# A change to a kernel

A Trainium2 kernel in raw Bass. Each change is traced through the code before it is run; then its result is given, and at the end why.

## The inputs

From the reference program:

~~~python
D_MODEL = 1024
BATCH = 1
SEQ = 512
DEPTH = 1
D_MIX = D_MODEL
NSA_HEADS = 8
NSA_KV_GROUPS = 2
NSA_HEAD_DIM = 64
NSA_HPG = NSA_HEADS // NSA_KV_GROUPS
CMP_BLOCK = 32
CMP_STRIDE = 16
CMP_HIDDEN = 256
SLC_BLOCK = 64
SLC_TOPK = 8
WINDOW = 512
FORCE_SCORE = 1e4
GLA_HEADS = 4
GLA_DK = 64
GLA_DV = 128
GLA_GATE_RANK = 16
GLA_TAU = 16.0
GLA_CHUNK = 64
ROPE_THETA = 500000.0
ROT_DIM = NSA_HEAD_DIM // 4
D_FF = 2816
CONV_W = 3
EPS = 1e-6
Q_BLOCK = 64
NEG = -1e30
NSA_Q_W = NSA_HEADS * NSA_HEAD_DIM
NSA_KV_W = NSA_KV_GROUPS * NSA_HEAD_DIM
GLA_QK_W = GLA_HEADS * GLA_DK
GLA_V_W = GLA_HEADS * GLA_DV
IN_SPLITS = [NSA_Q_W, 6 * NSA_KV_W, 3 * NSA_HEADS, GLA_QK_W, GLA_QK_W, GLA_V_W, GLA_GATE_RANK, GLA_V_W]
D_IN = sum(IN_SPLITS)
CHUNK = 64
N_META = 16
DN_HEADS = 8
DN_DK = 128
DN_DV = 256
DN_CONV = 4
DN_QK = DN_HEADS * DN_DK
DN_V = DN_HEADS * DN_DV
SB_HEADS = 8
SB_DH = 128
SB_W = SB_HEADS * SB_DH
SB_BLOCK = 128
D_FF_2 = -(-8 * D_MODEL // (3 * 256)) * 256
def setup_inputs(seed=0):
    out = dict(first_inputs(seed))
    for name, value in second_inputs(seed + 1).items():
        if name != "x":
            out[name + "_2"] = value
    return out
def setup_inputs(seed=0):
    import zlib
    import numpy as np
    out = dict(_drawn_inputs(seed))
    spreads = {}
    factors = {'nsa_q_norm': 8.0,
     'nsa_k_norm': 8.0,
     'cmp_pos_k': 8.0,
     'conv_b': 3.583,
     'norm_mix_gain_2': 5.141,
     'dn_out_norm_gain_2': 8.0,
     'sb_q_norm_gain_2': 27.957,
     'sb_k_norm_gain_2': 26.829,
     'norm_ffn_gain_2': 14.685}
    for name, (base, spread) in spreads.items():
        noise = np.random.default_rng([zlib.crc32(name.encode()), seed]).standard_normal(out[name].shape)
        drawn = base * np.exp(spread * noise) if base else spread * noise
        out[name] = __import__('jax').numpy.asarray(drawn.astype(out[name].dtype))
    for name, factor in factors.items():
        out[name] = (out[name] * factor).astype(out[name].dtype)
    return out
~~~

## The kernel

This version passes the check below. Parts that the changes do not touch are left out, as marked.

~~~python
from contextlib import ExitStack
import numpy as np
import concourse.bass as bass
from concourse import mybir
F32 = mybir.dt.float32
F32R = mybir.dt.float32r
ACT = mybir.ActivationFunctionType
ALU = mybir.AluOpType
AX = mybir.AxisListType
ds = bass.ds
P = 128
SEQ = 512
D = 1024
KT = D // P
TT = SEQ // P
# ... lines 16 to 33 left out
def const_array():
# ... lines 35 to 61 left out
    end = np.zeros(32, np.float32)
# ... lines 63 to 67 left out
    keep = np.zeros((P, TT, NSA_G, NSA_G, 32))
# ... lines 69 to 94 left out
def param_array(v):
# ... lines 96 to 106 left out
    wg = np.zeros((P, 256), np.float32)
# ... lines 108 to 197 left out
def chunk_product(K, pe, s, bank, x_hi, x_lo, ranges, indent=0):
# ... lines 199 to 209 left out
    K.cleared = K.live
    K.stage += 1
    K.live = [K.nc.alloc_semaphore(f"{n}_{K.stage}") for n in names]
# ... lines 213 to 215 left out
def cst(K, name, rows=P):
# ... lines 217 to 219 left out
def par(K, name, rows=P):
# ... lines 221 to 227 left out
def norm_sums(K, pe, bank):
    for i, x in enumerate((K.acc[:], K.sq[:, 1])):
# ... lines 230 to 249 left out
def residual_hi(K, act, z, d, gain, ready):
    act.wait_ge(z["added"], ready)
    act.activation(K.nx_hi[:, d, META:T2], K.h[:, d], ACT.Identity, scale=gain[:, d:d + 1]).then_inc(z["nx_hi"], 1)
    if d >= 2:
        act.wait_ge(z["acc"], max(d - 2, 1))
    act.activation(K.sq[:, d % 2], K.h[:, d], ACT.Square).then_inc(z["squares"], 1)
# ... lines 256 to 259 left out
def residual_acc(K, dve, z, d):
    dve.wait_ge(z["squares"], d + 1)
    if d >= 2:
        dve.wait_ge(z["acc"], d - 1)
    dve.tensor_tensor(K.acc[:], K.sq[:, 0] if d == 1 else K.acc[:], K.sq[:, d % 2], ALU.add).then_inc(z["acc"], 1)
ACT_OWN = 14
def out_ffn(K, conv, gain_ffn, gain_next, out):
    first, up0, down0 = K.at, K.at + KT, K.at + KT + 2 * FT
    n_all = KT + 2 * FT + FT
    names = ("out_done", "added", "z", "first_tap", "convolved", "silu", "act_full", "act_hi", "act_lo", "meta_in",
             "nx_hi", "nx_lo", "squares", "acc", "sums", "mean_square", "root", "factor", "spread", "fac",
             "nx_hi_next", "nx_lo_next", "squares_next", "acc_next")
    z = named_sems(K, *names)
    zn = {n: z[n + "_next"] for n in ("nx_hi", "nx_lo", "squares", "acc")} | {"added": z["added"]}
# ... lines 274 to 277 left out
    with ExitStack() as c:
# ... lines 279 to 283 left out
        with K.nc.Block() as block:
# ... lines 285 to 293 left out
            def _(pe):
# ... lines 295 to 307 left out
                for u in range(2 * FT):
# ... lines 309 to 320 left out
                    if u == 0:
                        pe.wait_ge(z["acc"], KT - 2)
                        pe.wait_ge(z["squares"], KT)
# ... lines 324 to 378 left out
            def _(dve):
                for d in range(KT):
# ... lines 381 to 384 left out
                    if d >= 2:
                        residual_acc(K, dve, z, d - 1)
# ... lines 387 to 410 left out
                            dve.wait_ge(z["first_tap"], 2 * p + kind + 1)
                            K.dve_chain.link(dve, dve.scalar_tensor_tensor(
                                y[:, 1:SEQ], zb[:, kind, 0:SEQ - 1], w1[:, kind, p:p + 1, 1], y[:, 1:SEQ], ALU.mult, ALU.add))
                            dve.scalar_tensor_tensor(y[:, 2:SEQ], zb[:, kind, 0:SEQ - 2], w1[:, kind, p:p + 1, 0], y[:, 2:SEQ],
                                                     ALU.mult, ALU.add).then_inc(z["convolved"], 1)
                        if kind == 1:
                            dve.wait_ge(z["silu"], p + 1)
                            if conv:
                                dve.wait_ge(z["convolved"], 2 * p + 2)
                                dve.tensor_tensor(y, y, g[:, pb], ALU.mult).then_inc(z["act_full"], 1)
                            else:
                                dve.wait_ge(z["z"], 2 * p + 2)
                                if p >= 2:
                                    dve.wait_ge(z["act_lo"], p - 1)
                                dve.tensor_tensor(y, zb[:, 1], g[:, pb], ALU.mult).then_inc(z["act_full"], 1)
                        if p or kind:
                            make_lo(K, dve, s + kind)
                low_part(FT - 1)
                if gain_next is not None:
                    dve.tensor_copy(K.nx_lo[:, :, 0:META], K.meta_lo[:].bitcast(F32))
                for _, kind, i in ends:
                    if kind == 0:
                        make_lo(K, dve, down0 + i)
                    else:
                        end = FT * (i + 1)
                        if end % 8 == 0:
                            dve.wait_ge(K.s_used, down0 + end // 8)
                        else:
                            dve.wait_ge(z["out_done"], i + 1 - i // 4)
                        dve.tensor_tensor(K.h[:, i], K.ps[:, (KT + 2 * FT + i) % 4, :], K.h[:, i], ALU.add).then_inc(z["added"], 1)
                        if gain_next is not None:
                            if i >= 1:
                                residual_lo(K, dve, zn, i - 1, gain_next)
                            if i >= 2:
                                residual_acc(K, dve, zn, i - 1)
                if gain_next is not None:
                    residual_lo(K, dve, zn, KT - 1, gain_next)
    K.at += n_all
def rope(K, dve, x, cos, sin, t):
    ch = K.dve_chain
    x1, x2 = x
    dve.tensor_tensor(t[0], x1, cos, ALU.mult)
    dve.tensor_tensor(t[1], x2, sin, ALU.mult)
    dve.tensor_tensor(t[2], x2, cos, ALU.mult)
    ch.link(dve, dve.tensor_tensor(t[3], x1, sin, ALU.mult))
    dve.tensor_tensor(x1, t[0], t[1], ALU.subtract)
    ch.link(dve, dve.tensor_tensor(x2, t[2], t[3], ALU.add))
TILES = (3, 0, 1, 2)
UNITS = [(t, i) for pair in (TILES[0:2], TILES[2:4]) for i in range(NSA_H // 2) for t in pair]
N_STEPS = 2 * len(UNITS)
PV_BANK = {3: 7, 0: 6, 1: 7, 2: 6}
N_IN = 24
def first_mixers(K, R, v):
    first = K.at
    z = named_sems(
        K, "gains_in", "consts_in", "params_in", "const1_in", "meta_in", "added", "x_in_1", "x_in_2", "x_in_3",
        "nx_hi", "nx_lo", "squares", "acc", "sums", "mean_square", "root", "factor", "spread", "fac",
        "rows_done", "rows_free", "cols_free", "meta_squares", "meta_mean", "meta_root", "meta_factor",
        "meta_spread", "meta_scaled", "meta_normed", "meta_hi", "mask_made",
        "gate_x", "gate_biased", "gate_ln", "log_a", "cum", "last", "exps", "k_decayed", "k_decayed_t", "k_decayed_rows",
        "states_in", "states", "scores_t", "masked_t", "o_sums", "o_free", "o_squares", "o_summed", "o_mean", "o_root",
        "o_factor", "o_normed", "o_gated", "o_t", "gates_t", "gates_free",
        "pairs_in", *[f"w1_in_{j}" for j in range(8)], "w1_used", "blocks", "gelu", "gelu_t", "gelu_rows", "cmp_out", "cmp_mean", "cmp_root",
        "cmp_k", "cmp_kt", "cmp_kt_free", "k_mean", "k_root", "k_rows", "k_t", "k_free",
# ... lines 475 to 481 stand in the diff
    cols = R.cols.rearrange("p (f t) -> p f t", f=8)
    q, kv, gv, gout = [rows[:, i] for i in range(4)]
    glr, gk, gq = cols[0:16, 3], cols[:, 4:6], cols[:, 6:8]
    x2 = R.qT
    tb = gout.rearrange("p t c -> p (t c)").rearrange("p (a j n) -> p a j n", a=2, j=CMP_J)
    gl, glt = R.cols[:, 0:256], R.cols[:, 512:768]
    sc = R.cols[:, 0:2048].rearrange("p (t h n) -> p t h n", t=TT, h=NSA_H)
    o = R.cols[:, 2048:4096].rearrange("p (t c) -> p t c", t=TT)
# ... lines 490 to 496 stand in the diff
    hm, msq, mxn = [R.kT[:, 0, at:at + P].rearrange("p (k m) -> p k m", k=KT) for at in (0, P, 2 * P)]
    k_sq = K.sq.rearrange("p a b -> p (a b)")
    ks = kv.rearrange("p t (b x) -> p t b x", b=2)[:, :, :, 0:P]
    with ExitStack() as c:
        mrs = scratch(K, c, "meta_rs", [META, 2])
        bl, dec = [scratch(K, c, n, [P, 2, 8]) for n in ("b_last", "decay")]
        o_ms, o_rs = [scratch(K, c, n, [P, 16]) for n in ("o_ms", "o_rs")]
        k_ms, k_rs = [scratch(K, c, n, [P, 16]) for n in ("k_ms", "k_rs")]
        q_ms, q_rs = [scratch(K, c, n, [P, 32]) for n in ("q_ms", "q_rs")]
        tmp = scratch(K, c, "rope_t", [P, 4, 64])
        kc, s64, t64 = scratch(K, c, "k_cmp", [64, 64]), scratch(K, c, "s64", [64, 4]), scratch(K, c, "t64", [64, 96])
        kcT, vcmp = scratch(K, c, "k_cmp_t", [P, P]), scratch(K, c, "v_cmp", [P, P])
        gates = scratch(K, c, "gates", [P, TT * 24])
        c_mx, c_sm, c_fc = [scratch(K, c, n, [P, TT, NSA_H]) for n in ("cmp_max", "cmp_sum", "cmp_factor")]
        mx, sm, fc = [scratch(K, c, n, [P, 4, 2]) for n in ("max", "sum", "factor")]
        ident_r, causal_r = [scratch(K, c, n, [P, P], F32R) for n in ("ident_r", "causal_r")]
        gain, mg = par(K, "g_attn"), par(K, "g_mix")
        gates4 = gates.rearrange("p (t h b) -> p t h b", t=TT, b=3)
        COL_BANK = (7, 0, 1, 2, 3, 0, 1, 2)
        COL_AT = (3, 4, 5, 6, 7, 0, 1, 2)
        with K.nc.Block() as block:
            @block.sync
            def _(sp):
                sp.dma_start(K.param[:, g0:g0 + gn], v["param"][:, g0:g0 + gn]).then_inc(z["gains_in"], 16)
                for i in range(4):
                    sp.dma_start(K.h[:, 2 * i:2 * i + 2], v["x"][:, 2 * i:2 * i + 2]).then_inc(z[f"x_in_{i}"], 16)
                    if i < RAW:
                        load_chunk(K, sp, i)
                sp.dma_start(K.const[:], v["const"][:, 0:K.const.shape[1]]).then_inc(z["consts_in"], 16)
                load_chunk(K, sp, RAW)
                sp.dma_start(hm, v["meta"]).then_inc(z["meta_in"], 16)
                sp.dma_start(K.param[:, 0:g0], v["param"][:, 0:g0]).then_inc(z["params_in"], 16)
                def w1_piece(j):
                    for kind in range(2):
                        w = (v["cmp_w1_k"], v["cmp_w1_v"])[kind].rearrange("(j p) n -> p j n", p=P)
                        sp.dma_start(w1[j][:, kind], w[:, 2 * j:2 * j + 2]).then_inc(z[f"w1_in_{j}"], 16)
                for s in range(HL, N_IN + HL):
                    load_chunk(K, sp, first + s)
                    if s == HL + 3:
                        sp.dma_start(K.const1[:], v["const"][:, K.const.shape[1]:]).then_inc(z["const1_in"], 16)
                    if s == 12:
                        sp.wait_ge(z["cum"], 1)
                        w1_piece(0)
                        w1_piece(1)
                    if s == 15:
                        sp.wait_ge(z["cols_free"], 7)
                        for kind in range(2):
                            for g in range(NSA_G):
                                src = cols[g * 64:g * 64 + 64, kind]
                                sp.dma_start(x2[0:64, 2 * kind + g, :], src).then_inc(z["pairs_in"], 16)
                                sp.dma_start(x2[64:128, 2 * kind + g, 0:SEQ - 1], src[:, 1:SEQ]).then_inc(z["pairs_in"], 16)
                    if s == 14:
                        sp.wait_ge(z["states_in"], 1)
                        w1_piece(2)
                    if s == 18:
                        sp.wait_ge(z["o_sums"], TT)
                        w1_piece(3)
                        w1_piece(4)
                    if s == 19:
                        w1_piece(5)
                        w1_piece(6)
                    if s == 20:
                        w1_piece(7)
            @block.tensor
            def _(pe):
# ... lines 562 to 705 left out
                        state_sums()
                    elif 22 <= n <= 26:
                        if n > 22:
                            linear_output(n - 23)
                        if n < 26:
                            linear_scores(n - 22)
                    elif n == 27:
                        gate_rows()
                    elif 28 <= n <= 35:
                        compress(n - 28)
                    elif n == 36:
                        k_transposes(0)
                    elif n == 37:
                        gelu_transposes()
                        k_transposes(1)
                    elif n == 38:
                        compressed_out()
                    elif n == 41:
                        compressed_kt()
                    elif n == 43:
                        q_transposes(0)
                    elif n == 44:
                        q_transposes(1)
                    elif n == 45:
                        q_transposes(2)
                        c_scores(0)
                    elif n == 46:
                        q_transposes(3)
                        c_scores(1)
                    elif n == 47:
                        c_scores(2)
                def product_rows(ch, gi, u):
                    s = first + ch
                    pe.wait_ge(K.s_lo, s + 1)
                    if gi == 0:
                        pe.wait_ge(z["nx_lo"], 2 * u + 2)
                    for t in range(TT):
                        if u == 0 and gi == 1:
                            pe.wait_ge(z["cols_free"], (6, 7, 8, 5)[t])
                        elif u == 0 and gi >= 2:
                            pe.wait_ge(z["rows_free"], 4 * (gi - 1) + t + 1)
                        for k2 in range(2):
                            k, w, a = 2 * u + k2, slice(k2 * 512, k2 * 512 + 512), META + t * P
                            out = K.ps[:, t, :]
                            pe.matmul(out, K.nx_hi[:, k, a:a + P], K.whi[:, s % HL, w], start=k == 0, stop=False)
                            pe.matmul(out, K.nx_lo[:, k, a:a + P], K.whi[:, s % HL, w], start=False, stop=False)
                            mm = pe.matmul(out, K.nx_hi[:, k, a:a + P], K.wlo[:, s % HL, w], start=False, stop=k == KT - 1)
                        if t == TT - 1:
                            mm.then_inc(K.s_used, 1)
                        elif u == 3:
                            mm.then_inc(z["rows_done"], 1)
                        if t == 1:
                            between(2 * ch + 1)
                    between(2 * ch + 2)
                def product_cols(ch, j):
                    s, bank = first + ch, COL_BANK[j]
                    pe.wait_ge(K.s_lo, s + 1)
                    if 1 <= j <= 4:
                        pe.wait_ge(z["rows_free"], bank + 1)
                    elif j >= 5:
                        pe.wait_ge(z["cols_free"], j - 3)
                    for k in range(KT):
                        mm = three(pe, K.ps[:, bank, :], K.whi[:, s % HL, k * P:(k + 1) * P], K.wlo[:, s % HL, k * P:(k + 1) * P],
                                   K.nx_hi[:, k, META:T2], K.nx_lo[:, k, META:T2], k == 0, k == KT - 1)
                        if k == 3:
# ... lines 771 to 776 stand in the diff
                pe.wait_ge(z["acc"], KT - 2)
                pe.wait_ge(z["squares"], KT)
                norm_sums(K, pe, 4)
                pe.wait_ge(z["meta_squares"], 1)
                for k in range(KT):
                    mm = pe.matmul(K.ps[0:META, 4, 8:9], msq[:, k], cst(K, "ones")[:, 0:1], start=k == 0, stop=k == KT - 1,
                                   skip_group_check=True)
                mm.then_inc(z["sums"], 1)
                for j in range(8):
                    product_cols(4 + j, j)
                for gi in range(1, 4):
                    for u in range(4):
                        product_rows(8 + 4 * gi + u, gi, u)
                def scores(w):
                    if w >= N_STEPS:
                        return
                    (t, i), b = UNITS[w // 2], w % 2
                    ext, j = (t + 1) * P, 2 * b + i // 2
                    if w >= 2:
                        pe.wait_ge(z["probs"], w - 1)
                    for a in range(2):
                        pe.matmul(K.ps[:, 2 * b + a, 0:ext], R.qT[64 * a:64 * a + 64, i, t * P:(t + 1) * P],
                                  R.kT[64 * a:64 * a + 64, j, 0:ext], start=True, stop=False, skip_group_check=True)
                    for a in range(2):
                        mm = pe.matmul(K.ps[:, 2 * b + a, t * P:ext], ident_r[:], causal_r[:], start=False, stop=True, skip_group_check=True)
                    mm.then_inc(z["scores"], 1)
                def transposed(w):
                    t, i = UNITS[w // 2]
                    for a in range(2):
                        pe.wait_ge(z[f"weights_{a}"], w + 1)
                        if w >= 1:
                            pe.wait_ge(z[f"probs_t_{a}"], w)
                        for kt in range(t + 1):
                            tr = pe.transpose(K.ps[:, 4 + a, kt * P:(kt + 1) * P], pr[:, w % 3, a, kt * P:(kt + 1) * P], ident)
                        tr.then_inc(z[f"transposed_{a}"], 1)
                def values(w):
                    (t, i), b = UNITS[w // 2], w % 2
                    bank, g = PV_BANK[t], i // 2
                    if b == 0:
                        if i == 0:
                            pe.wait_ge(z["c_free"], TILES.index(t) + 1)
                            if t in TILES[2:]:
                                pe.wait_ge(z["pv_free"], TILES.index(t) - 1)
                        pe.matmul(K.ps[:, bank, i * P:(i + 1) * P], vcmp[:], ptc[:, t, i], start=True, stop=False, skip_group_check=True)
                    for a in range(2):
                        pe.wait_ge(z[f"probs_t_{a}"], w + 1)
                    for kt in range(t + 1):
                        vv = kv[:, kt, 256 * b + P + g * 64:256 * b + P + g * 64 + 64]
                        for a in range(2):
                            mm = pe.matmul(K.ps[64 * a:64 * a + 64, bank, i * P:(i + 1) * P], vv, pt[:, w % 2, a, kt * P:(kt + 1) * P],
                                           start=False, stop=b == 1 and kt == t, skip_group_check=True)
                    mm.then_inc(z["pv"], 1)
                pe.wait_ge(z["rows_free"], 16)
                pe.wait_ge(z["mask_made"], 1)
                scores(0)
                scores(1)
                c_scores(3)
                c_transposes(0)
                c_transposes(1)
                scores(2)
                c_transposes(2)
                c_transposes(3)
                for w in range(N_STEPS):
                    scores(w + 3)
                    if w == 0:
                        pe.wait_ge(z["c_free"], 4)
                    transposed(w)
                    if w >= 1:
                        values(w - 1)
                pe.wait_ge(z["probs"], N_STEPS)
                for t in range(TT):
                    pe.wait_ge(z["o_gated"], t + 1)
                    for hh in range(GLA_H):
                        tr = pe.transpose(K.ps[:, t, hh * P:(hh + 1) * P], o[:, t, hh * P:(hh + 1) * P], ident)
                    tr.then_inc(z["o_t"], 1)
                values(N_STEPS - 1)
# ... lines 853 to 869 stand in the diff
                act.activation(msq, hm, ACT.Square).then_inc(z["meta_squares"], 1)
                def rows_out(gi, t, func=ACT.Identity):
                    if t < TT - 1:
                        act.wait_ge(z["rows_done"], 3 * gi + t + 1)
                    else:
                        act.wait_ge(K.s_used, first + (4, 16, 20, 24)[gi])
                    dst = (gv, kv, q, gout)[gi][:, t]
                    return act.activation(dst, K.ps[:, t, :], func, scale=K.t_rs[:, t:t + 1])
                def linear_out(t):
                    act.wait_ge(z["o_sums"], t + 1)
                    ins = act.activation(o[:, t].rearrange("p (f b c) -> p b f c", f=2, b=2),
                                         K.ps[:, 6:8, 0:256].rearrange("p b (f c) -> p b f c", f=2), ACT.Copy)
                    ins.then_inc(z["o_free"], 1)
                    act.wait_ge(z["o_free"], t + 1)
                    if t >= 1:
                        act.wait_ge(z["o_summed"], t)
                    act.activation(K.acc[:], o[:, t], ACT.Square).then_inc(z["o_squares"], 1)
                def k_out(i):
                    act.wait_ge(z["k_t"], i + 1)
                    act.activation(R.kT[:, i], K.ps[:, 6 + i % 2, :], ACT.Copy).then_inc(z["k_free"], 1)
                def q_out(j):
                    act.wait_ge(z["q_t"], j + 1)
                    act.activation(R.qT[:, :, TILES[j] * P:(TILES[j] + 1) * P],
                                   K.ps[:, 4 + j % 2, :].rearrange("p (i q) -> p i q", i=4), ACT.Copy).then_inc(z["q_free"], 1)
                def c_exp(j):
                    act.wait_ge(z["c_shifted"], j + 1)
                    act.activation(sc[:, j], sc[:, j], ACT.Exp).then_inc(z["c_exp"], 1)
                def c_out(j):
                    act.wait_ge(z["c_t"], j + 1)
                    act.activation(ptc[:, TILES[j]], K.ps[:, (7, 6, 4, 5)[j], :].rearrange("p (i q) -> p i q", i=4),
                                   ACT.Copy).then_inc(z["c_free"], 1)
                for c_ in range(N_IN):
                    if c_ == 3:
                        make_hi(K, act, first + c_)
                        norm_root(K, act, z)
                        act.wait_ge(z["meta_mean"], 1)
                        act.activation(mrs[:, 1:2], mrs[:, 0:1], ACT.Sqrt).then_inc(z["meta_root"], 1)
                        act.wait_ge(z["factor"], 1)
                        for t in range(TT):
                            rows_out(0, t).then_inc(z["rows_free"], 1)
                    elif c_ == 5:
                        act.wait_ge(z["gate_biased"], 1)
                        ch.link(act, act.activation(e1[:], la[:], ACT.Abs))
                        ch.link(act, act.activation(e1[:], e1[:], ACT.Exp, scale=-1.0))
                        act.activation(e1[:], e1[:], ACT.Ln, bias=1.0).then_inc(z["gate_ln"], 1)
                        make_hi(K, act, first + c_)
                    elif c_ == 6:
                        make_hi(K, act, first + c_)
                        act.wait_ge(z["last"], 1)
                        act.activation(eb[:], K.ps[:, 6:8, :], ACT.Exp, scale=1.0 / 16)
                        for f in range(2):
                            for ck in range(8):
                                act.activation(ekd[:, f, ck * CH:(ck + 1) * CH], K.ps[:, 6 + f, ck * CH:(ck + 1) * CH], ACT.Exp,
                                               bias=bl[:, f, ck:ck + 1], scale=-1.0 / 16)
                        act.activation(enb[:], K.ps[:, 6:8, :], ACT.Exp, scale=-1.0 / 16)
                        act.activation(dec[:], bl[:], ACT.Exp).then_inc(z["exps"], 1)
                    elif c_ == 7:
                        make_hi(K, act, first + c_)
                        act.wait_ge(z["meta_normed"], 1)
                        act.activation(K.meta_hi[:], mxn, ACT.Copy).then_inc(z["meta_hi"], 1)
                        act.wait_ge(z["const1_in"], 16)
                        act.activation(ident_r[:], cst(K, "ident"), ACT.Copy)
                        act.activation(causal_r[:], cst(K, "causal"), ACT.Copy).then_inc(z["mask_made"], 1)
                    elif c_ == 8:
# ... lines 934 to 976 left out
                    elif c_ == 19:
                        for t in range(TT):
                            if t == TT - 1:
                                make_hi(K, act, first + c_)
                            rows_out(2, t)
                            act.activation(q_sq[:, t], K.ps[:, t, :], ACT.Square, scale=K.t_rs[:, t:t + 1]).then_inc(z["rows_free"], 1)
                        act.wait_ge(z["q_mean"], 1)
                        act.activation(q_rs[:], q_ms[:], ACT.Sqrt).then_inc(z["q_root"], 1)
                    elif c_ == 20:
                        make_hi(K, act, first + c_)
                        q_out(0)
                    elif c_ == 21:
                        make_hi(K, act, first + c_)
                        q_out(1)
                        q_out(2)
                    elif c_ == 22:
                        make_hi(K, act, first + c_)
                        q_out(3)
                        c_exp(0)
                        c_exp(1)
                    elif c_ == 23:
                        for t in range(TT):
                            if t == TT - 1:
                                make_hi(K, act, first + c_)
                            rows_out(3, t, ACT.Silu).then_inc(z["rows_free"], 1)
                    else:
                        make_hi(K, act, first + c_)
                def exps(w):
                    if w >= N_STEPS:
                        return
                    t, i = UNITS[w // 2]
                    act.wait_ge(z["maxima"], w + 1)
                    if w >= 3:
                        act.wait_ge(z["transposed_1"], w - 2)
                    for a in range(2):
                        last = act.activation(pr[:, w % 3, a, 0:(t + 1) * P], K.ps[:, 2 * (w % 2) + a, 0:(t + 1) * P], ACT.Exp,
                                              bias=mx[:, w % 4, a:a + 1], accum_out=sm[:, w % 4, a:a + 1])
                    last.then_inc(z["probs"], 1)
                def pv_hi(w):
                    t, i = UNITS[w // 2]
                    if w % 2 == 1 and i == 3:
                        act.wait_ge(z["pv"], w + 1)
                        act.activation(K.mx_hi[:, 0:4, t * P:(t + 1) * P], K.ps[:, PV_BANK[t], :].rearrange("p (i q) -> p i q", i=4),
                                       ACT.Copy).then_inc(z["pv_hi"], 1)
                c_exp(2)
                exps(0)
                c_out(0)
                c_out(1)
                exps(1)
                c_exp(3)
                c_out(2)
                c_out(3)
                for w in range(N_STEPS):
                    exps(w + 2)
                    act.wait_ge(z["transposed_0"], w + 1)
                    act.activation(pt[:, w % 2, 0, 0:(UNITS[w // 2][0] + 1) * P], K.ps[:, 4, 0:(UNITS[w // 2][0] + 1) * P],
                                   ACT.Copy).then_inc(z["probs_t_0"], 1)
                    if w >= 2:
                        pv_hi(w - 2)
                for t in range(TT):
                    act.wait_ge(z["o_t"], t + 1)
                    act.activation(K.mx_hi[:, 4:8, t * P:(t + 1) * P], K.ps[:, t, :].rearrange("p (h q) -> p h q", h=4),
                                   ACT.Copy).then_inc(z["gla_hi"], 1)
                for w in (N_STEPS - 2, N_STEPS - 1):
                    pv_hi(w)
            @block.vector
            def _(dve):
                ch = K.dve_chain
                cos = cst(K, "cos").rearrange("p (t d) -> p t d", d=8)
# ... lines 1046 to 1060 stand in the diff
                    dve.wait_ge(K.s_used, first + 5 + j)
                    at = 512 * COL_AT[j]
                    dve.tensor_tensor(R.cols[:, at:at + 512], K.ps[:, COL_BANK[j], :], K.fac[:, META:T2], ALU.mult).then_inc(z["cols_free"], 1)
                def mask(t):
                    dve.wait_ge(z["scores_t"], t + 1)
                    if t >= 2:
                        dve.wait_ge(z["o_sums"], t - 1)
                    dve.tensor_tensor(am[:, t % 2].rearrange("p (f b) c -> p b f c", b=2),
                                      K.ps[:, 4:6, 0:256].rearrange("p b (f c) -> p b f c", f=2),
                                      cst(K, "tri_incl").unsqueeze(1).unsqueeze(1).to_broadcast([P, 2, 2, P]),
                                      ALU.mult).then_inc(z["masked_t"], 1)
                def o_sum(t):
                    dve.wait_ge(z["o_squares"], t + 1)
                    dve.tensor_reduce(o_ms[:, 4 * t:4 * t + 4], K.acc.rearrange("p (h c) -> p h c", h=4), AX.X, ALU.add).then_inc(z["o_summed"], 1)
                def blocks(kind):
                    pe_ = par(K, ("pe_k", "pe_v")[kind])
                    for g in range(NSA_G):
                        xs = x2[:, 2 * kind + g, :].rearrange("p (n s) -> p s n", s=16)
                        for hf in range(2):
                            dve.tensor_tensor(tb[:, kind, 8 * hf:8 * hf + 8, 32 * g:32 * g + N_CMP], xs[:, 0:16:2, hf:hf + N_CMP],
                                              bc(pe_[:, 8 * hf:8 * hf + 8], [P, 8, N_CMP], 2), ALU.add).then_inc(z["blocks"], 1)
                def k_normed(b):
                    kb = ks[:, :, b].rearrange("p t (g d) -> p t g d", g=2)
                    r = k_rs[:, 8 * b:8 * b + 8].rearrange("p (t g) -> p t g", t=TT)
                    ch.link(dve, dve.tensor_tensor(kb, kb, bc(r, [P, TT, 2, 64], 3), ALU.mult))
                    k_gain = par(K, f"k_gain{b + 1}").unsqueeze(1).unsqueeze(1).to_broadcast([P, TT, 2, 64])
                    ch.link(dve, dve.tensor_tensor(kb, kb, k_gain, ALU.mult))
                    rope(K, dve, (kb[:, :, :, 0:8], kb[:, :, :, 8:16]), bc(cos, [P, TT, 2, 8], 2), bc(sin, [P, TT, 2, 8], 2),
                         [tmp[:, i].rearrange("p (t g d) -> p t g d", t=TT, g=2) for i in range(4)])
                    dve.nop().then_inc(z["k_rows"], 1)
                def q_normed(j):
                    t = TILES[j]
                    qt = q[:, t].rearrange("p (h d) -> p h d", d=64)
                    dve.wait_ge(z["q_gained"], j + 1)
                    ch.link(dve, dve.tensor_tensor(qt, qt, bc(q_rs[:, 8 * t:8 * t + 8], [P, 8, 64], 2), ALU.mult))
                    rope(K, dve, (qt[:, :, 0:8], qt[:, :, 8:16]), bc(cos[:, t], [P, 8, 8], 1), bc(sin[:, t], [P, 8, 8], 1),
                         [tmp[:, i].rearrange("p (h d) -> p h d", h=8) for i in range(4)])
                    dve.nop().then_inc(z["q_rows"], 1)
                def c_max(j):
                    dve.wait_ge(z["c_scores"], j + 1)
                    ch.link(dve, dve.tensor_tensor(
                        sc[:, j].rearrange("p (g h) n -> p g h n", g=2),
                        K.ps[:, (7, 6, 4, 5)[j], :].rearrange("p (g h n) -> p g h n", g=2, h=4),
                        bc(cbias[:, TILES[j]], [P, 2, 4, 64], 2), ALU.add))
                    dve.tensor_reduce(c_mx[:, j], sc[:, j], AX.X, ALU.max, negate=True).then_inc(z["c_max"], 1)
                def c_factor(j):
                    t = TILES[j]
                    dve.wait_ge(z["c_exp"], j + 1)
                    ch.link(dve, dve.tensor_reduce(c_sm[:, j], sc[:, j], AX.X, ALU.add))
                    ch.link(dve, dve.reciprocal(c_fc[:, j], c_sm[:, j]))
                    dve.scalar_tensor_tensor(c_fc[:, j], c_fc[:, j], seen[:, t:t + 1], gates4[:, t, :, 0],
                                             ALU.mult, ALU.mult).then_inc(z["c_factor"], 1)
                for c_ in range(N_IN):
                    if c_ == 3:
                        make_lo(K, dve, first + c_)
                        norm_factor(K, dve, z, 4)
                        dve.tensor_scalar(mrs[:, 0:1], K.ps[0:META, 4, 8:9], 1.0 / D, EPS, ALU.mult, ALU.add).then_inc(z["meta_mean"], 1)
                        dve.wait_ge(z["meta_root"], 1)
                        dve.reciprocal(mrs[:, 1:2], mrs[:, 1:2]).then_inc(z["meta_factor"], 1)
                        dve.tensor_tensor(mxn, hm, bc(mg, [P, KT, META], 2), ALU.mult).then_inc(z["meta_scaled"], 1)
                    elif c_ == 4:
                        norm_fac(K, dve, z, 5)
                        dve.wait_ge(z["fac"], 1)
                        cols_out(0)
                        make_lo(K, dve, first + c_)
# ... lines 1126 to 1226 left out
                    elif c_ == 19:
                        make_lo(K, dve, first + c_)
                        dve.wait_ge(z["rows_free"], 12)
                        ch.link(dve, dve.tensor_reduce(q_ms[:], q_sq.rearrange("p t (h d) -> p (t h) d", d=64), AX.X, ALU.add))
# ... lines 1231 to 1271 left out
                def pv_lo(w):
                    t, i = UNITS[w // 2]
                    if w % 2 == 1 and i == 3:
                        dve.wait_ge(z["pv_hi"], TILES.index(t) + 1)
                        dve.tensor_tensor(K.mx_lo[:, 0:4, t * P:(t + 1) * P], K.ps[:, PV_BANK[t], :].rearrange("p (i q) -> p i q", i=4),
                                          K.mx_hi[:, 0:4, t * P:(t + 1) * P].bitcast(F32), ALU.subtract).then_inc(z["pv_free"], 1)
# ... lines 1278 to 1292 left out
                for t in range(TT):
                    dve.wait_ge(z["gla_hi"], t + 1)
# ... lines 1295 to 1344 left out
        K.const1 = scratch(K, c, "const_1", [P, v["const"].shape[1] - K.const.shape[1]])
# ... lines 1346 to 1357 left out
A_K = A_V + 4096
# ... lines 1359 to 1363 left out
def mixed(K, at, *dims, rows=slice(0, P)):
    n = int(np.prod(dims))
    return shaped(K.mx_f[rows, at:at + n], dims)
GATE_BY = "p (g m j) -> p g m j"
class DeltaOutput:
    SEMS = ("o_squares", "o_mean", "o_root", "o_factor", "o_normed", "o_t", "o_silu", "o_gated", "o_hi", "o_lo")
    ORDER = [(j, f, p) for j in range(2) for f in range(2) for p in range(2)]
    def __init__(self, K, S, z):
        self.K, self.S, self.z = K, S, z
        self.dz = mixed(K, M_DZ, KT, SEQ)
        self.squares, self.ss, self.y = region(K, A_K, 16, DN_V), region(K, A_END, 48), region(K, A_ST, 2, SEQ)
    def act(self, act, step):
        K, z, ss = self.K, self.z, self.ss
        rows = self.S.v.rearrange("p m j c -> p (m j) c")
        if step in (0, 1):
            for i in range(8 * step, 8 * step + 8):
                last = act.activation(self.squares[:, i], rows[:, i], ACT.Square, accum_out=ss[:, i:i + 1])
# ... lines 1381 to 1398 left out
        K, z, ss = self.K, self.z, self.ss
# ... lines 1400 to 1426 left out
        K, z = self.K, self.z
# ... lines 1428 to 1438 left out
class HeadNorms:
    SEMS = ("n_squares", "n_sums", "n_factor", "n_spread", "n_normed")
    def __init__(self, K, z, sq, rt, heads, eps, scales, gains):
        self.K, self.z, self.sq, self.rt, self.heads, self.eps, self.scales, self.gains = K, z, sq, rt, heads, eps, scales, gains
    def square(self, act, i):
        b = i // 4
        if b and i % 4 == 0:
            act.wait_ge(self.z["n_sums"], b)
        act.activation(self.sq[:, i % 4], self.heads[i], ACT.Square).then_inc(self.z["n_squares"], 1)
    def sums(self, pe, b):
# ... lines 1449 to 1451 left out
        for h, (a, e) in enumerate(FULL):
            for c in range(4):
                mm = pe.matmul(self.K.ps[32 * c:32 * c + 32, 4 + h, 0:HALF], cst(self.K, "pick"), self.sq[:, c, a:e],
# ... lines 1455 to 1457 left out
        K, rt = self.K, self.rt.rearrange("p (a b) -> p a b", a=2)
# ... lines 1459 to 1473 left out
        K = self.K
# ... lines 1475 to 1486 left out
        self.K, self.S, self.z, self.vT, self.v_meta_t, self.grp = K, S, z, vT, v_meta_t, grp
# ... lines 1488 to 1490 left out
        K, S, (kind, i, j) = self.K, self.S, unit
# ... lines 1492 to 1506 left out
        K, S, (kind, i, j) = self.K, self.S, unit
# ... lines 1508 to 1517 left out
        K, S, (kind, i, j) = self.K, self.S, unit
        dve.wait_ge(self.z["r_rows"], count)
        ps, a = K.ps[:, bank], 16 * self.grp + 4 * i
# ... lines 1521 to 1542 left out
def front(K, S, grp):
# ... lines 1544 to 1553 left out
    vT = mixed(K, M_DZ, KT * SEQ).rearrange("p (j f m b n) -> p j f m b n", j=2, f=2, m=8, b=2)
    v_meta_t = mixed(K, M_DZ + KT * SEQ, KT, META)
    zc, y = mixed(K, M_BUF, 2, T2 + 3), mixed(K, M_BUF + 2 * (T2 + 3), 2, T2)
    rt = mixed(K, M_BUF + 4 * T2 + 6, T2)
    at_ab = M_BUF + 5 * T2 + 6
    abT = mixed(K, at_ab, T2, rows=slice(0, 16))
    xa, e1, ea, bb = [mixed(K, at_ab + T2 + 40 * i, 40) for i in range(4)]
    pre = region(K, A_PRE, KT, SEQ)
    gate_dst = pre if grp == 0 else K.sq
    k_meta = K.sq[:, 0, 0:KT * META].rearrange("p (k m) -> p k m", k=KT)
    sq = region(K, A_K, 4, T2)
# ... lines 1565 to 1568 left out
    norms = HeadNorms(K, z, sq, rt, [conv_of(i)[0] for i in range(8)], EPS, (1.0, 128.0 ** -0.5), (None, None))
# ... lines 1570 to 1580 left out
    with K.nc.Block() as block:
# ... lines 1582 to 1672 left out
        def _(act):
            def silu(i):
# ... lines 1675 to 1681 left out
                if i < 8:
                    act.wait_ge(z["silu"], i + 1)
                    norms.square(act, i)
# ... lines 1685 to 1829 left out
        kt, which = divmod(j, 3)
# ... lines 1831 to 1841 left out
def delta_rule(K, S, grp, n_side, dst, gate_dst):
# ... lines 1843 to 1855 left out
    with ExitStack() as c:
        own = K.h[:].rearrange("p a b -> p (a b)")
        ug, dt, lw, x1, a1, rr, x2 = [mixed(K, M_BUF + 8 * CH * i, 8, CH) for i in range(7)]
# ... lines 1859 to 2233 left out
def stick_breaking(K, qT, kT, v):
    z = named_sems(K, "set", "masks", "scores", "factors", "w", "turned", "wt_a", "wt_b", "wt_c", "pv", "o")
# ... lines 2236 to 2238 left out
    keep, beta = mixed(K, 0, 2, T2), mixed(K, 2 * T2, 2, T2)
    sep, none = mixed(K, 4 * T2, 424), mixed(K, 4 * T2 + 424, T2)
    wT = mixed(K, 3072, 2, WT)
# ... lines 2242 to 2251 left out
    with K.nc.Block() as block:
        @block.tensor
        def _(pe):
# ... lines 2255 to 2294 left out
            def values(h):
# ... lines 2296 to 2303 left out
                mm.then_inc(z["pv"], 1)
# ... lines 2305 to 2315 left out
        def _(act):
# ... lines 2317 to 2323 left out
            act.preload_act_table_set("sigmoid_and_others")
# ... lines 2325 to 2329 left out
            for h in range(SB_H):
# ... lines 2331 to 2333 left out
                if h >= 1:
                    act.wait_ge(z["pv"], h)
# ... lines 2336 to 2350 left out
            act.wait_ge(z["pv"], SB_H)
# ... lines 2352 to 2388 left out
def second_attention_products(K, S, qT, kT, v_rows):
# ... lines 2390 to 2394 left out
    vT = mixed(K, M_DZ, KT, T2)
# ... lines 2396 to 2403 left out
    with K.nc.Block() as block:
# ... lines 2405 to 2451 left out
        def _(act):
# ... lines 2453 to 2458 left out
            for u, (kind, i) in enumerate(plan):
# ... lines 2460 to 2462 left out
                if u == 5:
                    act.wait_ge(z["free"], 4)
                    for i in range(4):
                        norms[0].square(act, i)
# ... lines 2467 to 2471 left out
                if u == 8:
                    act.wait_ge(z["free"], 8)
                    for i in range(4, 8):
                        norms[0].square(act, i)
                if u == 14:
                    act.wait_ge(z["keys_in"], 16)
                    act.wait_ge(z["q_n_sums"], 2)
                    for i in range(4):
                        norms[1].square(act, i)
                if u in (16, 20):
                    norms[1].factor(act, (u - 16) // 4)
                if u == 17:
                    for i in range(4, 8):
                        norms[1].square(act, i)
# ... lines 2486 to 2520 left out
def merge_second(K, qT):
    first = K.at
    z = named_sems(K, "free", "o_hi", "o_lo", "gate_in", "gates", "sum", "hi", "h_in")
    pre, g, y = region(K, A_PRE, KT, SEQ), mixed(K, KT * SEQ, KT, SEQ), region(K, A_ST, 2, SEQ)
# ... lines 2525 to 2573 left out
def block2(K, v):
    with ExitStack() as c:
        at = next_place(K.nc)
        K.arena = scratch(K, c, "arena", [P, A_END + 512])
        K.arena_r = K.nc.alloc_sbuf_tensor_at("arena_split", [P, A_END + 512], F32R, offset=at)
        S = Core()
        S.g, S.g_cum, S.eg, S.beg, S.ea, S.beta = [region(K, A_S + 40 * i, 40) for i in range(6)]
        S.egl = region(K, A_S + 240, 2, 32)
        S.qk, S.v = region(K, A_QK, 8, T2), region(K, A_V, 8, 2, DN_V)
        S.k, S.kd = [region(K, at, 8, 2, P) for at in (A_K, A_KD)]
        S.state = region(K, A_ST, HG, DN_V)
        S.v_meta, S.kd_meta = region(K, A_ST, 1024, rows=slice(0, META)), region(K, A_END, 512, rows=slice(0, META))
        for grp in range(2):
            front(K, S, grp)
            pre = region(K, A_PRE, KT, SEQ)
            delta_rule(K, S, grp, 2 * KT - 1, mixed(K, M_DZ, KT, SEQ), (lambda i: pre[:, i]) if grp == 0 else (lambda i: K.sq[:, i % 2]))
# ... lines 2590 to 2594 left out
def core_setup(nc, ctx, v, n_stream):
    K = Core()
    K.live, K.cleared, K.uid = [], [], 0
    K.nc, K.stage, K.at, K.stream, K.n_stream = nc, 0, 0, v["stream"], n_stream
    def sb(name, shape, dt=F32):
        return ctx.enter_context(nc.sbuf_tensor(name, shape, dt))
    K.ps = ctx.enter_context(nc.psum_tensor("ps", [P, 8, 512], F32))
    K.raw = sb("raw", [P, RAW, 1024])
    K.whi, K.wlo = sb("whi", [P, HL, 1024], F32R), sb("wlo", [P, HL, 1024], F32R)
    K.h = sb("h_sb", [P, KT, SEQ])
    K.const, K.param = sb("const_sb", [P, CONST_COLS["of block 1"][0]]), sb("param_sb", [P, PARAM_N])
    at = next_place(nc)
    K.nx_hi, K.nx_lo = sb("nx_hi", [P, KT, T2], F32R), sb("nx_lo", [P, KT, T2], F32R)
    K.nx_f = nc.alloc_sbuf_tensor_at("nx_floats", [P, 2, KT * T2], F32, offset=at)
    K.s_out = ctx.enter_context(nc.semaphore("out_written"))
    at = next_place(nc)
    K.mx = sb("mixer_out", [P, 2, KT, SEQ], F32R)
    K.mx_hi, K.mx_lo = K.mx[:, 0], K.mx[:, 1]
    K.mx_f = nc.alloc_sbuf_tensor_at("mixer_floats", [P, 2 * KT * SEQ], F32, offset=at)
    K.meta_hi, K.meta_lo = sb("meta_hi", [P, KT, META], F32R), sb("meta_lo", [P, KT, META], F32R)
    K.fac, K.acc, K.sq = sb("fac", [P, T2]), sb("acc", [P, SEQ]), sb("sq", [P, 2, SEQ])
    K.t_ss, K.t_rs = sb("t_ss", [P, TT]), sb("t_rs", [P, TT])
    K.s_raw = [ctx.enter_context(nc.semaphore(f"raw_in_{i}")) for i in range(RAW)]
    K.s_hi, K.s_lo, K.s_used = [ctx.enter_context(nc.semaphore(n)) for n in ("hi_made", "lo_made", "chunk_used")]
    K.act_chain = Chain(ctx.enter_context(nc.semaphore("act_step")))
    K.dve_chain = Chain(ctx.enter_context(nc.semaphore("dve_step")))
    K.pool_chain = Chain(ctx.enter_context(nc.semaphore("pool_step")))
# ... lines 2622 to 2624 left out
def scratch(K, ctx, name, shape, dt=F32):
# ... lines 2626 to 2629 left out
        K = core_setup(nc, ctx, v, N_STREAM1 + N_STREAM2)
        K.h_dram, K.gate_dram, K.gate_dn_dram, K.keys_dram = v["h"], v["gate"], v["gate_dn"], v["keys"]
# ... lines 2632 to 2654 left out
~~~

## The check

Each version is built for the chip and then run in the instruction-level simulator with its race detector on. The run must end, and the outputs must be finite and agree with the reference within bounds. A version can fail by a data race, a semaphore race, a deadlock, NaN or inf, wrong values, a read of memory that it has not written, or a refusal by the build. The simulator fills memory that was never written with NaN and refuses most reads of bytes that still belong to an earlier tile. The race detector takes semaphore waits and drains, with what follows from them, as order. Queue order serves between TensorE's matmuls and transposes, except in the row-tile case below; on another engine it does not order a compute instruction's write after an earlier compute instruction's read, whatever the distance. It also counts as data races, when nothing orders them, two engines on one PSUM bank and 32-partition quadrant, reads included; two matmuls from different row tiles of one tiling mode into one bank and quadrant; and two Pool instructions in which different Q7 cores both read or both write the same 16 partitions, the cores being counted from each operand's start partition. A wait on an engine's compute instruction covers its earlier compute instructions. Most reads of SBUF or PSUM bytes last written under another tensor's name are refused, padding included.

## Change 1, to the kernel above

~~~diff
--- before.py
+++ after.py
@@ -475,7 +475,7 @@
         "q_squares", "q_mean", "q_root", "q_gained", "q_rows", "q_t", "q_free",
         "c_scores", "c_max", "c_shifted", "c_exp", "c_factor", "c_weights", "c_t", "c_free",
         "scores", "maxima", "probs", "weights_0", "weights_1", "transposed_0", "transposed_1", "probs_t_0", "probs_t_1",
-        "pv", "pv_hi", "pv_free", "gla_hi")
+        "pv", "pv_hi", "pv_free", "gla_hi", "zeros")
     z["x_in_0"] = K.live[5]
     g0, gn = PARAM_COLS["g_attn"][0], 4 * KT
     rows = R.rows.rearrange("p (g t c) -> p g t c", g=4, t=TT)
@@ -490,7 +490,7 @@
     eb, enb, ekd = [mixed(K, at, 2, SEQ) for at in (0, 1024, 3072)]
     kdr, am, st = mixed(K, 2048, TT, 256), mixed(K, 3072, 2, GLA_H, P), mixed(K, 4096, 8, 2, P)
     la, e1 = [mixed(K, at, TT, 256) for at in (6144, 7168)]
-    q_sq = mixed(K, 6144, TT, 512)
+    q_sq, zeros = mixed(K, 6144, TT, 512), mixed(K, 7168, 512)
     w1 = [mixed(K, at, 2, 2, 256) for at in (6144, 7168, 2048, 0, 1024, 4096, 5120, 3072)]
     pr, pt = shaped(K.nx_f[:, 0, 0:3072], (3, 2, SEQ)), shaped(K.nx_f[:, 1, 0:2048], (2, 2, SEQ))
     ptc = shaped(K.nx_f[:, 1, 2048:4096], (TT, 4, P))
@@ -771,6 +771,9 @@
                             between(2 * ch + 1)
                     mm.then_inc(K.s_used, 1)
                     between(2 * ch + 2)
+                pe.wait_ge(z["zeros"], 1)
+                for _ in range(4):
+                    pe.matmul(K.ps[:, 7, :], zeros[:, 0:P], zeros, start=True, stop=True)
                 for u in range(4):
                     product_rows(u, 0, u)
                 pe.wait_ge(z["consts_in"], 16)
@@ -853,17 +856,22 @@
             @block.scalar
             def _(act):
                 ch = K.act_chain
+                def square(k):
+                    if k >= 2:
+                        act.wait_ge(z["acc"], max(k - 2, 1))
+                    act.activation(K.sq[:, k % 2], K.h[:, k], ACT.Square).then_inc(z["squares"], 1)
+                act.preload_act_table_set("sqrt_and_others")
                 act.wait_ge(z["gains_in"], 16)
                 for k in range(KT):
                     if k % 2 == 0:
                         act.wait_ge(z[f"x_in_{k // 2}"], 16)
                     act.activation(K.nx_hi[:, k, META:T2], K.h[:, k], ACT.Identity, scale=gain[:, k:k + 1]).then_inc(z["nx_hi"], 1)
-                    if k in (1, 3):
+                    if k in (0, 2):
                         act.wait_ge(K.s_raw[k // 2], 16)
                         act.activation(K.whi[:, k // 2], K.raw[:, k // 2], ACT.Copy).then_inc(K.s_hi, 1)
-                    if k >= 2:
-                        act.wait_ge(z["acc"], max(k - 2, 1))
-                    act.activation(K.sq[:, k % 2], K.h[:, k], ACT.Square).then_inc(z["squares"], 1)
+                    if k >= 1:
+                        square(k - 1)
+                square(KT - 1)
                 act.wait_ge(K.s_raw[0], 32)
                 act.activation(K.whi[:, 2], K.raw[:, 0], ACT.Copy).then_inc(K.s_hi, 1)
                 act.wait_ge(z["meta_in"], 16)
@@ -1046,15 +1054,16 @@
                 sin = cst(K, "sin").rearrange("p (t d) -> p t d", d=8)
                 cbias = cst(K, "cmp_bias").rearrange("p (t g n) -> p t g n", t=TT, g=2)
                 seen = cst(K, "cmp_seen")
+                dve.memset(zeros, 0.0).then_inc(z["zeros"], 1)
                 dve.memset(K.fac[:, 0:META], 1.0)
                 dve.wait_ge(z["gains_in"], 16)
                 for k in range(KT):
                     residual_lo(K, dve, z, k, gain)
-                    if k in (1, 3):
+                    if k in (0, 2):
                         dve.wait_ge(K.s_hi, k // 2 + 1)
                         dve.tensor_tensor(K.wlo[:, k // 2], K.raw[:, k // 2], K.whi[:, k // 2].bitcast(F32), ALU.subtract).then_inc(K.s_lo, 1)
-                    if 1 <= k < KT - 1:
-                        residual_acc(K, dve, z, k)
+                    if k >= 2:
+                        residual_acc(K, dve, z, k - 1)
                 dve.wait_ge(K.s_hi, HL)
                 dve.tensor_tensor(K.wlo[:, 2], K.raw[:, 0], K.whi[:, 2].bitcast(F32), ALU.subtract).then_inc(K.s_lo, 1)
                 def cols_out(j):
~~~

### Trace

1. The diff, hunk by hunk.
 - Semaphore list: "zeros" appended last.
 - Views: `zeros = mixed(K, 7168, 512)`, float columns 7168 to 7679 of `K.mx_f`, inside `e1` (7168 to 8191), `q_sq` and `w1[1]`.
 - PE: wait for `zeros`, then four F32 matmuls into bank 7, before `product_rows(u, 0, u)`.
 - ACT: a table preload; chunk splits move from k = 1, 3 to k = 0, 2; squares lag one step through `square(k)`. Touches `K.sq`, `squares`, `acc`, `s_hi`, `whi`.
 - DVE: memset of `zeros` with an increment; splits move to k = 0, 2; `residual_acc` runs at k >= 2 with argument k - 1. Touches `K.acc`, `acc`, `s_lo`, `wlo`.

2. The name list. `z["x_in_0"] = K.live[5]` depends on position. Counting gains_in, consts_in, params_in, const1_in, meta_in, added gives index 5 for "added". The new name comes after "gla_hi", so the index holds. The stage held 110 names and now holds 111, against the 256 on the core, of which some are reserved; the full live total needs unprinted lines, and the growth is one.

3. The first bytes of `zeros`. The writer is `dve.memset(zeros, 0.0)`, through `mx_f`; the reader is the matmul through the same `zeros` view, so the name is "mixer_floats" on both sides. All 512 columns and 128 partitions are written before `.then_inc(z["zeros"], 1)`, and PE waits for 1. Nothing DVE waits on precedes the memset: `cos`, `sin`, `cbias` and `seen` are views. The wait is met at once.

4. Operand legality. Stationary `zeros[:, 0:P]` is [128, 128], moving `zeros` is [128, 512], output `K.ps[:, 7, :]` is 512 fp32, one bank. Both operands are F32 in SBUF, and the existing `cst(K, "ones")` product already uses F32. No F32R operand is involved, so no rounded-producer question arises. `mixed` with a single dim also occurs as `mixed(K, ..., T2)`. Values are 0 times 0, hence finite.

5. Bank 7. Does a later user collide? The next printed writer is `product_cols(4, 0)` with `COL_BANK[0] = 7`, also on PE, with `start=k == 0`. The Trainium skill's PSUM page states that matmuls start and complete in program order, and a first matmul with the clear flag overwrites. The warm-up groups are each start and stop, so no group stays open. The first reader, `cols_out(0)`, waits `K.s_used, first + 5`, increments that PE makes after these matmuls. `product_rows` uses banks 0 to 3 and `norm_sums` is given bank 4. No other engine touches bank 7 in that time in the printed lines.

6. Reuse of the `zeros` bytes. ACT writes `e1` at c_ == 5. Is that ordered after the PE reads? At c_ == 3 ACT runs `rows_out(0, t)`, which waits `rows_done >= 1`, an increment on a PE matmul issued after the four. A wait on an engine's compute instruction covers its earlier compute instructions, so the reads are done, and the DVE memset before them too. `w1_piece(1)` waits for `cum`, later still, and `q_sq` is at c_ == 19. `la` ends at column 7167 and `st` at 6143, so neither overlaps. DVE's printed c_ == 3 and 4 code writes none of these columns.

7. The ACT loop by hand. k=0: x_in_0, nx_hi 1, raw 0 at 16, whi[0], s_hi 1. k=1: nx_hi 2, square(0), squares 1. k=2: x_in_1, nx_hi 3, raw 1 at 16, whi[1], s_hi 2, square(1), squares 2. k=3: nx_hi 4, square(2) waits acc 1. k=4: square(3) waits acc 1. k=5: square(4) waits acc 2. k=7: square(6) waits acc 4. After the loop square(7) waits acc 5. Total squares 8, as before.

8. The DVE loop. k=0: residual_lo(0), s_hi 1, wlo[0], s_lo 1. k=1: residual_lo(1). k=2: residual_lo(2), s_hi 2, wlo[1], then residual_acc(1): squares 2, acc 1, from sq[0] and sq[1]. k=3: residual_acc(2): squares 3, acc 1, giving acc 2. k=7: residual_acc(6): squares 7, giving acc 6. The old loop made arguments 1 to 6 as well. PE's `wait_ge(z["acc"], KT - 2)` is 6 and `squares` 8, both reached.

9. Can the two loops block each other? square(2) needs acc 1, which needs nx_hi 3, s_hi 2 and squares 2, all issued by ACT at k=2 or earlier. square(4) at k=5 needs acc 2, which needs squares 3 from k=3 and nx_hi 4. square(7) needs acc 5, which needs squares 6. acc 6 needs squares 7, before square(7). The body of `residual_lo` is left out; its input nx_hi for step d is issued before the lagging square in every trip. No cycle appears.

10. Buffer reuse in `K.sq`. square(2) overwrites sq[0], read by residual_acc(1): acc 1 covers it. square(3) overwrites sq[1], read by the same instruction: acc 1. square(4) overwrites sq[0], read by residual_acc(2): acc 2. square(7) overwrites sq[1], read by residual_acc(5): acc 5. `norm_sums` adds `K.acc` (squares 0 to 6) and `K.sq[:, 1]` (square 7), so the sum is complete.

11. SP against the earlier splits. SP issues x pair 0, raw chunk 0, x pair 1, raw chunk 1, so raw 0 arriving before square(0) depends on nothing computed. The third split waits `s_raw[0]` at 32, whose load follows chunk 0's hi and lo; those now happen earlier. DVE's `wlo` split waits `s_hi` 1 and 2, matching ACT's order.

12. The preload. `preload_act_table_set` is called elsewhere with another set, and "sqrt_and_others" is a set named by the Trainium skill's ScalarE page, which also says cheap functions such as copy and identity fill every set. The page says loads are placed before activations that need one, so results do not hinge on it.

13. Weighing. No printed line yields a fault. The riskiest new access is the PE read of columns 7168 to 7679 against the later `e1` write, closed by ACT's `rows_done` wait at c_ == 3; the tightest handshake is square(2) with acc 1, also closed. The forecast is a pass, with left-out lines as the remaining risk.

Verdict before the run: it passes the check (chance of passing: 90 in 100).

### Result

The version passed the check. It also gave the right result on a Trainium2 chip.

## Why change 1 passed

A near version failed with a data race:

~~~text
RaceCondition: Single-core race (core 0)
WRITE(acc) without proper synchronization with prior op READ(acc) which is PE instruction #4, but this WRITE is only synchronized with PE instructions through #0.
Prior Instruction I-149 :  PE Matmult out=[dt.float32@ps_set+3584:[[4096, 128], [1, 512]]] in=[dt.float32@acc_set:[[512, 128], [1, 512]], dt.float32@acc_set:[[512, 128], [1, 128]]] start_tensor_calc=True stop_tensor_calc=True tile_size=(128, 128) tile_position=(0, 0) 
[cut]
~~~

From that version to this one:

~~~diff
--- before.py
+++ after.py
@@ -491,5 +491,5 @@
     kdr, am, st = mixed(K, 2048, TT, 256), mixed(K, 3072, 2, GLA_H, P), mixed(K, 4096, 8, 2, P)
     la, e1 = [mixed(K, at, TT, 256) for at in (6144, 7168)]
-    q_sq = mixed(K, 6144, TT, 512)
+    q_sq, zeros = mixed(K, 6144, TT, 512), mixed(K, 7168, 512)
     w1 = [mixed(K, at, 2, 2, 256) for at in (6144, 7168, 2048, 0, 1024, 4096, 5120, 3072)]
     pr, pt = shaped(K.nx_f[:, 0, 0:3072], (3, 2, SEQ)), shaped(K.nx_f[:, 1, 0:2048], (2, 2, SEQ))
@@ -774,5 +774,5 @@
                 pe.wait_ge(z["zeros"], 1)
                 for _ in range(4):
-                    pe.matmul(K.ps[:, 7, :], K.acc[:, 0:P], K.acc[:], start=True, stop=True)
+                    pe.matmul(K.ps[:, 7, :], zeros[:, 0:P], zeros, start=True, stop=True)
                 for u in range(4):
                     product_rows(u, 0, u)
@@ -1055,5 +1055,5 @@
                 cbias = cst(K, "cmp_bias").rearrange("p (t g n) -> p t g n", t=TT, g=2)
                 seen = cst(K, "cmp_seen")
-                dve.memset(K.acc[:], 0.0).then_inc(z["zeros"], 1)
+                dve.memset(zeros, 0.0).then_inc(z["zeros"], 1)
                 dve.memset(K.fac[:, 0:META], 1.0)
                 dve.wait_ge(z["gains_in"], 16)
~~~

The four added matmuls read their operand with no increment of their own, so whatever next writes those bytes must be ordered after PE by some later PE increment. `zeros = mixed(K, 7168, 512)` sits in the first half of `e1`. Its next printed writer is ACT's `act.activation(e1[:], la[:], ACT.Abs)` at `c_ == 5`. At `c_ == 3` ACT has already passed `act.wait_ge(z["rows_done"], 3 * gi + t + 1)` with value 1, an increment on a PE matmul issued after the four. The check's statement that a wait on an engine's compute instruction covers its earlier compute instructions closes the pair.

The near version read `K.acc` instead. The message names I-149, a Matmult from `acc_set` into `ps_set+3584` (7 × 512, bank 7), and a WRITE(acc) synchronized with PE only through #0. The writing instruction is not printed; likely it is `residual_acc(K, dve, z, 1)`. That call waits for `squares` 2, an ACT count with no printed PE dependency. The three hunks move only the operand and its memset, so the moved address is what removes the race. The rule comes from the check and the message. Harm on a chip from the near race was not run; bank 7 is rewritten by `product_cols(4, 0)`, which passes `k == 0` to `three`, whose body is left out.

The trace in hindsight. Step 6 decided it: it asked who next overwrites the `zeros` bytes and closed that with the `rows_done` wait, the ordering the near version lacked for `K.acc`. Recounts agree: 110 names then 111, columns 7168 to 7679, `acc` ending at 6, `square(7)` waiting for 5. Steps 9 and 11 rested partly on the left-out `residual_lo` and `load_chunk`; steps 5 and 6 on the left-out `between` body and DVE lines, and step 5's `start=k == 0` on the left-out body of `three`, to which `product_cols` passes `k == 0`; step 4 on the type of `R.kT`, which is not printed. The pass settles these for the simulator, and the near message shows float32 operands of this shape accepted; the chip result was also right.

To carry over. When warm-up matmuls read a buffer, find the next writer of those bytes and the wait that puts it after a later increment of PE; a wait on ACT's `squares` gave none here, while ACT's `rows_done` wait did.
